# A change to a kernel

A Trainium2 kernel in raw Bass. Each change is traced through the code before it is run; then its result is given, and at the end why.

## The inputs

From the reference program:

~~~python
D_MODEL = 1024
BATCH = 1
SEQ = 256
DEPTH = 2
DEC_BATCH = 8
DEC_SEQ = 1
PAST_LEN = 1024
PAGE_SIZE = 128
N_EVEN = (DEPTH + 1) // 2
N_ODD = DEPTH // 2
MIX_WIDTH = D_MODEL
CONV_CH = MIX_WIDTH // 2
CONV_GROUPS = 8
CONV_W = 3
SGU_CH = MIX_WIDTH // 2
SGU_GROUPS = 4
SGU_GROUP_CH = SGU_CH // SGU_GROUPS
CHUNK = 128
N_HEADS = 16
HEAD_DIM = MIX_WIDTH // N_HEADS
N_KV_HEADS = 4
GROUP = N_HEADS // N_KV_HEADS
ROPE_DIM = HEAD_DIM // 4
ROPE_THETA = 500000.0
IDX_HEADS = 8
IDX_DIM = 64
IDX_ROPE_DIM = IDX_DIM // 4
TOPK_MAX = 256
Q_BLOCK = 64
D_FF = 256 * ((8 * D_MODEL // 3 + 255) // 256)
N_EXPERTS = 8
TOP_K = 2
D_EXPERT = D_MODEL
ALPHA = (2 * DEPTH) ** 0.25
BETA = (8 * DEPTH) ** -0.25
LN_EPS = 1e-5
EVEN_IN = 3 * CONV_CH + 2 * SGU_CH
EVEN_SPLITS = [CONV_CH, 2 * CONV_CH, 3 * CONV_CH, 3 * CONV_CH + SGU_CH]
Q_END = N_HEADS * HEAD_DIM
K_END = Q_END + N_KV_HEADS * HEAD_DIM
V_END = K_END + N_KV_HEADS * HEAD_DIM
QI_END = V_END + IDX_HEADS * IDX_DIM
~~~

The reference program's inputs, by name, type and shape:

~~~text
x_prompt: float32 [1, 256, 1024]
x_sample: float32 [8, 1, 1024]
cache_k: float32 [1, 80, 128, 4, 64]
cache_v: float32 [1, 80, 128, 4, 64]
cache_kidx: float32 [1, 80, 128, 64]
state_conv: float32 [1, 8, 2, 512]
page_table: int32 [8, 8]
ln1_g: float32 [2, 1024]
ln1_b: float32 [2, 1024]
ln2_g: float32 [2, 1024]
ln2_b: float32 [2, 1024]
w_in_even: float32 [1, 1024, 2560]
conv_w: float32 [1, 3, 512]
sgu_ln_g: float32 [1, 512]
sgu_ln_b: float32 [1, 512]
sgu_w: float32 [1, 4, 128, 128]
sgu_b: float32 [1, 4, 128]
w_out_even: float32 [1, 1024, 1024]
ffn_w1: float32 [1, 1024, 2816]
ffn_w3: float32 [1, 1024, 2816]
ffn_w2: float32 [1, 2816, 1024]
w_in_odd: float32 [1, 1024, 2120]
w_out_odd: float32 [1, 1024, 1024]
router_w: float32 [1, 1024, 8]
router_b: float32 [1, 8]
moe_w1: float32 [1, 8, 1024, 1024]
moe_w3: float32 [1, 8, 1024, 1024]
moe_w2: float32 [1, 8, 1024, 1024]
~~~

## The kernel

This version passes the check below. Parts that the changes do not touch are left out, as marked.

~~~python
from contextlib import ExitStack
import numpy as np
import concourse.bass as bass
from concourse import mybir
F32 = mybir.dt.float32
I32 = mybir.dt.int32
U32 = mybir.dt.uint32
ALU = mybir.AluOpType
ACT = mybir.ActivationFunctionType
AX = mybir.AxisListType.X
P = 128
D = 1024
KD = D // P
TP, TS = 256, 8
T = TP + TS
CH = 512
# ... lines 17 to 19 left out
CAP = 96
# ... lines 21 to 35 left out
QI, KI, KK, VV, QQ = 0, 4, 5, 7, 9
ROPED = [QI, QI + 1, QI + 2, QI + 3, KI, KK, KK + 1] + [QQ + c for c in range(KD)]
class Count:
    def __init__(self, sem):
        self.sem, self.base, self.k, self.phase = sem, 0, 0, 0
    def inc(self, ins, by=1):
        ins.then_inc(self.sem, by)
# ... lines 43 to 51 left out
def build(nc, x_cols, cache_k, cache_v, cache_kidx, state_conv, state_cols, vec_cols, page_table,
# ... lines 53 to 57 left out
    with ctx:
# ... lines 59 to 61 left out
        def sem(name):
            return ctx.enter_context(nc.semaphore(name))
# ... lines 64 to 68 left out
        hT = sb("hT", [P, KF, T])
        yT = sb("yT", [P, KD, T])
# ... lines 71 to 73 left out
        rope = sb("rope", [P, 2, T])
# ... lines 75 to 78 left out
        mean = sb("mean", [P, T])
        var = sb("var", [P, T])
        rstd = sb("rstd", [P, T])
        silu = sb("silu", [P, 2, T])
        eps = sb("eps", [P, 1])
# ... lines 84 to 89 left out
        ktv = sb("ktv", [P, 2, 512])
# ... lines 91 to 103 left out
        gate = sb("gate", [P, 4, 3])
# ... lines 105 to 121 left out
        stat = fin[:].rearrange("p t c -> p (t c)")
        mx8p = sb("mx8p", [P, 8])
        ident = square[:, 0, :]
        rot = square[:, 1, :]
        swap = square[:, 2, :]
        before = square[:, 3, :]
        all1 = square[:, 4, :]
        ps = [ctx.enter_context(nc.psum_tensor(f"ps{i}", [P, 512], F32)) for i in range(8)]
# ... lines 130 to 142 left out
        S = [scr[:, 2048 + 1024 * i:3072 + 1024 * i].rearrange("p (u h s) -> p u h s", u=2, h=2) for i in range(2)]
        PT = [scr[:, a:a + 1024] for a in (4096, 5120, 0)]
# ... lines 145 to 148 left out
        qw = cache[:, 1088:1856].rearrange("p (j b w) -> p j b w", j=2, b=TS)
# ... lines 150 to 187 left out
        olast = flat(yT)[0:CAP, 0:D]
        orow = flat(yT)[:, 0:1024].rearrange("p (t n) -> p t n", t=4)
# ... lines 190 to 201 left out
        bnp = mean[:, 0:144].rearrange("p (t c) -> p t c", t=3)
        mv = var[:, 0:6].rearrange("p (t a) -> p t a", t=3)
        tstd, tscale, nmean, nbias = rstd[:, 0:3], rstd[:, 4:7], rstd[:, 8:11], rstd[:, 12:15]
        lsb = silu[:, 0, :]
        gbc = [flat(sqT)[:, D * a:D * a + D] for a in range(2)]
        res = scr[:, :].rearrange("p (t k d) -> p t k d", t=3, k=2)
        silug = silu[:].rearrange("p a t -> p (a t)")[:, 0:512].rearrange("p (a n) -> p a n", a=2)
# ... lines 209 to 217 left out
        group_free = sem("group_free")
# ... lines 219 to 221 left out
        fold_done, hid_done, biased = sem("fold_done"), sem("hid_done"), sem("biased")
# ... lines 223 to 225 left out
        vt_done, vt_copied = sem("vt_done"), sem("vt_copied")
        z_done, z_t, z_copied = sem("z_done"), sem("z_t"), sem("z_copied")
        rot_done, roped, cosd = sem("rot_done"), sem("roped"), sem("cosd")
        tok_t, tok_copied = sem("tok_t"), sem("tok_copied")
# ... lines 230 to 236 stand in the diff
        page_in = [sem(f"page_in{i}") for i in range(2)]
        page_stored = [sem(f"page_stored{i}") for i in range(2)]
        wrow_done, prep_done, qi_ready, wm_done = sem("wrow_done"), sem("prep_done"), sem("qi_ready"), sem("wm_done")
        sdots_done, srel_done, sscore_done, x_copied = sem("sdots_done"), sem("srel_done"), sem("sscore_done"), sem("x_copied")
        ge_done, tally_done, key_read = sem("ge_done"), sem("tally_done"), sem("key_read")
        qw_done = sem("qw_done")
        k_in = [sem(f"k_in{i}") for i in range(2)]
        v_in = [sem(f"v_in{i}") for i in range(2)]
        k_mm = sem("k_mm")
# ... lines 246 to 274 left out
        G_MIX = G_EIN + 16
        G_EOUT = G_MIX + 8
        G_UP = G_EOUT + KD
        G_DOWN = G_UP + 2 * KF
        G_OIN = G_DOWN + KD
# ... lines 280 to 297 left out
        def _(sp):
# ... lines 299 to 351 left out
            for i in range(2):
                sp.wait_ge(page_stored[i], 16 * NPG * TS // 2)
# ... lines 354 to 367 left out
            sp.wait_ge(group_done, G_OIN)
            sp.dma_start(yT[:, 0:2, :].rearrange("p c t -> p (c t)")[:, 0:512], c_mask[:, 0:512]).then_inc(mask_in, 16)
# ... lines 370 to 373 left out
            sp.wait_ge(group_done, G_OIN + 4)
# ... lines 375 to 383 left out
            def load_expert(s, e, i):
                if s < 4:
                    for w, src in enumerate((moe_w1[0], moe_w3[0])):
                        rows = src[bass.ds(e, 1), 256 * s:256 * s + 256, :]
                        load(home(s, i), moe_slab(s, i)[:, :, w, :], rows.rearrange("e (k p) n -> p (e k) n", p=P))
                else:
                    rows = moe_w2[0][bass.ds(e, 1), CH * (s - 4):CH * (s - 4) + CH, :]
# ... lines 391 to 405 left out
            sp.wait_ge(group_done, G_OIN + 14)
            load_keys(1)
            load_keys(3)
            sp.wait_ge(group_done, G_OIN + 18)
# ... lines 410 to 413 left out
            sp.dma_start(kv(k_p), ktv[:, :, 0:256]).then_inc(kv_stored, 16)
            sp.dma_start(kv(v_p), ktv[:, :, 256:512]).then_inc(kv_stored, 16)
# ... lines 416 to 453 left out
        def _(pool):
# ... lines 455 to 460 left out
            pool.memset(eps[:], EPS).then_inc(pool_consts, 1)
            n = 0
            for dst, src in ((vec[:], vec_cols), (wsT, sgu_w), (stT, state_cols),
                             (flat(hT)[:, 0:512], sgu_b.rearrange("l g i -> l (g i)").to_broadcast([P, 512])),
                             (str_, state_conv[0].rearrange("b w c -> (b w) c")),
                             (w00[:, 0, :], sgu_w[0:1, :, 0].to_broadcast([P, 4])),
                             (w00[:, 1, :], sgu_b[0, :, 0:1].rearrange("g a -> a g").to_broadcast([P, 4]))):
# ... lines 468 to 475 left out
            pool.dma_start(rope[:], c_rope.rearrange("a p t -> p a t")).then_inc(idx_in, 16)
# ... lines 477 to 481 left out
            for pg in range(NPG):
                src = page_table[:, pg:pg + 1].rearrange("b a -> a b").to_broadcast([16, TS])
# ... lines 484 to 493 left out
            def gather_v(b):
                pool.indirect_dma_start(out=vraw[b], out_offset=None, in_=vrows,
                                        in_offset=off(0, b)).then_inc(v_in[b % 2], 16)
            def cosine(q, group):
                if q < 4:
                    pool.wait_ge(biased, 4)
                else:
                    pool.wait_ge(group_free, G_OIN + group + 1)
# ... lines 502 to 508 stand in the diff
                                        in_offset=off(0, b)).then_inc(ki_in, 16)
            gather_page(0)
            pool.wait_ge(ki_in, 16 * TS)
# ... lines 512 to 518 left out
            for b in range(TS):
                if b + 1 < TS:
# ... lines 521 to 527 left out
                                   ).then_inc(page_stored[b % 2], 16)
            for q in range(5):
                cosine(q, q)
            for q in range(5, 7):
# ... lines 532 to 541 stand in the diff
            for a, v in enumerate((ln1_g, ln1_b)):
                pool.dma_start(gbc[a], v[1:2, :].to_broadcast([P, D])).then_inc(gb_in, 16)
            pool.wait_ge(rows_cleared, 16)
            pool.wait_ge(rowk_ready, 1)
# ... lines 546 to 555 left out
            for a, v in enumerate((ln2_g, ln2_b)):
                for j in range(4):
                    pool.dma_start(lgb[32 * j:32 * j + 32, a, :],
                                   v[1:2, 256 * j:256 * j + 256].to_broadcast([32, 256])).then_inc(gb_in, 16)
            def rows_of(i, n):
                return r_rows[rows_at(i):rows_at(i) + n, :] if isinstance(i, int) else r_rows[bass.ds(rows_at(i), n), :]
            def one_pass(i, nt, fetch=CAP):
# ... lines 563 to 565 left out
                rows = rows_of(i, 32 * nt).rearrange("(t p) n -> p t n", p=32)
                for j in range(4):
                    pool.dma_start(rows[:, :, 256 * j:256 * j + 256],
# ... lines 569 to 588 left out
        def _(pe):
# ... lines 590 to 593 left out
                loads[s].k += by
                pe.wait_ge(slab_in[s], loads[s].base + loads[s].k)
            def bank():
                g = done.base + done.k
# ... lines 598 to 607 stand in the diff
                    mm = pe.matmul(out, lhs(k), rhs(k), start=(k == 0), stop=(k == n - 1))
                done.inc(mm)
            def stats(c, n, src, sq, ready):
                if c == 0 and got[0]:
                    pe.wait_ge(var_done, got[0])
                pe.wait_ge(*ready)
# ... lines 614 to 621 left out
            def strips(c, src, ready):
                if c == 1:
                    pe.wait_ge(var_done, got[0])
                pe.wait_ge(*ready)
# ... lines 626 to 632 left out
            def totals():
# ... lines 634 to 636 left out
                pe.matmul(ps[4][:, 0:T], strip[:, 0:1].to_broadcast([P, P]), var[:], start=True, stop=True)
                pe.matmul(ps[5][:, 0:T], strip[:, 1:2].to_broadcast([P, P]), var[:], start=True,
                          stop=True).then_inc(stats_done, 1)
            def opening(blocks, raw, scaled, g0, scaled0):
                for i, lhs in enumerate(blocks):
                    out = bank()[:, 0:T + 2]
                    for k in range(KD):
                        if i == 0:
                            if k == KD - 2:
                                strips(KD - 1, raw, (group_free, g0 + KD))
# ... lines 647 to 651 left out
            def turn_rows(c):
                pe.wait_ge(group_free, G_OOUT + c + 1)
# ... lines 654 to 666 left out
            for n, s in enumerate(S_EIN[0:4]):
                for j in range(4):
# ... lines 669 to 672 left out
                    ready = (lambda k: (x_in[k // 2], 32)) if n == 0 and j == 0 else None
# ... lines 674 to 707 left out
            for n, sl in enumerate(S_EOUT):
                arrived(sl)
                for j in range(4):
                    c = 4 * n + j
                    ready = (lambda k: (group_free, G_MIX + k + 1)) if c == 0 else None
                    group(lambda k: slab(sl, KD, 512)[:, mixed[k], P * j:P * j + P], lambda k: y(mixed[k]), KD,
                          ready=ready)
                    if c == 0:
                        tails()
                    if c in (2, 4, 6):
                        strips(c - 1, rT, (group_free, G_EOUT + c))
            def up(s, by=32, first=False):
                arrived(s, by)
                for j in range(2):
                    for a, v in enumerate(up_views(s)):
                        ready = (lambda k: (x_ready, 4 + k + 1)) if first and j == 0 and a == 0 else None
                        group(lambda k: v[:, k, P * j:P * j + P], lambda k: rT[:, k, :], KD, ready=ready)
# ... lines 725 to 734 left out
            for i in range(2):
                for pair in range(2):
# ... lines 737 to 739 left out
                    for j in range(2):
                        c = 4 * i + 2 * pair + j
                        first = (lambda k: (group_free, G_UP + 2 * k + 2)) if c == 0 else None
                        group(lambda k: slab(pr[k // 11], 11, 256)[:, k % 11, P * j:P * j + P],
                              lambda k: hT[:, k, :], KF, ready=first)
                        if c in (2, 4, 6):
                            strips(c - 1, xT, (group_free, G_DOWN + c))
                        if c == 1:
                            pe.wait_ge(wr_copied, 1)
            pe.wait_ge(idx_in, 16 * 15)
# ... lines 750 to 765 stand in the diff
                out = ps[7][:, 288 + s:289 + s]
                pe.matmul(out, bdiag, sst[:, 1:2], start=True, stop=True).then_inc(tally_done, 1)
            def dots(u):
                t, c0 = u // 2, 2 * (u % 2)
                L = P * (t + 1)
                for half in range(2):
                    if u:
                        pe.wait_ge(rel_done, 2 * (u - 1) + half + 1)
                    for c in range(2):
                        mm = pe.matmul(ps[5 + half][:, 256 * c:256 * c + L],
                                       hT[64 * half:64 * half + 64, QI + c0 + c, P * t:P * t + P],
                                       hT[64 * half:64 * half + 64, KI, 0:L], start=True, stop=True)
                    mm.then_inc(dots_done, 1)
            wqi, wkk, wq = slab(5, KD, 512), slab(1, KD, 512), [slab(2, KD, 512), slab(3, KD, 512)]
# ... lines 780 to 783 left out
            oin(kiw, 0, ready=lambda k: (x_ready, 4 + KD + k + 1))
            rotate(QI, 0)
            oin(kiw, 1, m=8, mid=lambda: rotate(QI + 1, 1))
            arrived(1)
            oin(wkk, 0, mid=lambda: rotate(QI + 2, 2))
            rotate(QI + 3, 3)
            oin(wkk, 1, mid=lambda: rotate(KI, 4))
            pe.wait_ge(group_free, G_OIN + 6)
# ... lines 792 to 795 left out
            pe.wait_ge(roped, 4)
            pe.matmul(ps[7][:, 0:32].rearrange("p (c b) -> p c b", c=4), swap, hT[:, QI:QI + 4, TP:T],
                      start=True, stop=True).then_inc(prep_done, 1)
            oin(wkk, 2, mid=lambda: rotate(KK, 6))
            pe.wait_ge(roped, 5)
            dots(0)
            oin(wkk, 3, mid=lambda: rotate(KK + 1, 7))
            dots(1)
            def sample_dots():
# ... lines 805 to 812 left out
                for half in range(2):
                    for j in range(4):
                        mm = pe.matmul(ps[7][32 * j:32 * j + 32, 256 + 8 * half:264 + 8 * half],
                                       qiB[0:64, 4 * half + j, :], hT[0:64, KI, TP:T], start=True, stop=True)
# ... lines 817 to 824 left out
                    mm = pe.matmul(ps[7][:, 272:280], wm[:, 2 * half, :], relB[:, 1024 + 8 * half:1032 + 8 * half],
                                   start=(half == 0), stop=(half == 1))
                mm.then_inc(sscore_done, 1)
# ... lines 828 to 834 stand in the diff
                    dots(2 + i)
                if i == 2:
# ... lines 837 to 844 stand in the diff
                    pe.wait_ge(x_copied, 3)
                    for t in range(2):
                        for c in range(4):
                            mm = pe.transpose(ps[5 + t][:, P * c:P * c + P], hT[:, KK + c, P * t:P * t + P], ident)
                    mm.then_inc(tok_t, 1)
                if i == 7:
                    pe.wait_ge(tok_copied, 2)
                    for c in range(4):
                        pe.transpose(ps[5][0:8, P * c:P * c + P], hT[:, KK + c, TP:T], ident)
# ... lines 854 to 859 stand in the diff
                pe.wait_ge(qw_done, 1)
                for par in range(2):
                    for jj in range(2):
                        for j in range(4):
                            mm = pe.matmul(ps[6][32 * j:32 * j + 32, 0:8],
                                           qw[:, jj, 2 * j + par, 16 - 16 * par:48 - 16 * par], hT[:, KK + jj, TP:T],
                                           start=(par == 0 and jj == 0), stop=(par == 1 and jj == 1))
                mm.then_inc(own_done, 1)
            def k_logits(par, hf):
                if hf == 0:
                    pe.wait_ge(k_in[par], 64)
                for jj in range(2):
                    for j in range(4):
                        mm = pe.matmul(ps[2 + hf][32 * j:32 * j + 32, :].rearrange("p (g t) -> p g t", g=4),
                                       qw[:, jj, 2 * j + par, 16 - 16 * par:48 - 16 * par],
                                       KT[2 * j + par][:, 4 * hf:4 * hf + 4, jj, :],
                                       start=(par == 0 and jj == 0), stop=(par == 1 and jj == 1))
                mm.then_inc(k_mm, 2)
            def logits(u):
                t, c0 = u // 4, 2 * (u % 4)
                L = P * (t + 1)
                for half in range(2):
# ... lines 882 to 884 left out
                    for c in range(2):
                        mm = pe.matmul(out[:, 256 * c:256 * c + L],
                                       hT[64 * half:64 * half + 64, QQ + c0 + c, P * t:P * t + P],
                                       hT[64 * half:64 * half + 64, KK + c0 // 4, 0:L], start=True, stop=True)
                    mm.then_inc(lg_done, 1)
# ... lines 890 to 896 stand in the diff
                    pe.wait_ge(own_read, 1)
                for k in range(nb):
                    for c in range(2):
                        mm = pe.transpose(ps[6][:, P * (2 * k + c):P * (2 * k + c) + P],
                                          S[u % 2][:, half, c, P * k:P * k + P], ident)
                mm.then_inc(pt_done, 1)
            def values(u):
                t, c0 = u // 4, 2 * (u % 4)
                nb = t + 1
                pe.wait_ge(pt_copied, 2 * u + 2)
                if u:
                    pe.wait_ge(o_copied, u)
                else:
                    pe.wait_ge(key_read, 7)
# ... lines 911 to 924 stand in the diff
                for r in range(RUN):
                    for j in range(4):
                        pe.matmul(ps[2 + par][32 * j:32 * j + 32, 0:256], PTs[:, r, 32 * j:32 * j + 32],
                                  vraw[2 * j + par][:, 256 * r:256 * r + 256], start=(r == 0), stop=False)
                pe.wait_ge(spt_copied, 3)
                pe.matmul(ps[2 + par][:, 0:256], PTs[0:8, 8, :], kvs[0:8, 256:512],
                          start=False, stop=True).then_inc(sv_done, 1)
            pe.wait_ge(group_free, G_OOUT)
            pe.wait_ge(roped, len(ROPED))
            pe.wait_ge(tok_copied, 5)
# ... lines 935 to 945 stand in the diff
                    values(u - 1)
                else:
                    k_logits(1, 0)
                probs_t(u, 1)
# ... lines 950 to 956 stand in the diff
                        for r in range(4):
                            mm = pe.transpose(ps[2 + a][:, P * r:P * r + P], SS[:, 4 * a + r:1024:RUN], ident)
                    mm.then_inc(spt_done, 1)
                if u == 5:
                    pe.wait_ge(spt_copied, 2)
                    pe.transpose(ps[3][0:8, 0:P], SS[:, 1024:1032], ident).then_inc(spt_done, 1)
# ... lines 963 to 965 left out
            for par in range(2):
                pe.wait_ge(om_done, par + 1)
            for j in range(2):
                for par in range(2):
                    mm = pe.matmul(ps[2][:, 32 * j:32 * j + 32], om[par][:, P * j:P * j + P], pickq,
                                   start=(par == 0), stop=(par == 1))
# ... lines 972 to 974 left out
            for n, sl in enumerate(S_OOUT):
                arrived(sl, 64)
                for j in range(4):
                    c = 4 * n + j
                    ready = (lambda k: (o_copied, 7 if k < 6 else 8)) if c == 0 else None
                    group(lambda k: slab(sl, KD, 512)[:, k, P * j:P * j + P], y, KD, ready=ready)
# ... lines 981 to 986 left out
            def keep_busy(n):
                for _ in range(n):
                    pe.matmul(ps[2][:, :], ident, square[:, 1:5, :].rearrange("p a q -> p (a q)"), start=True, stop=True)
# ... lines 990 to 1158 left out
        def _(act):
# ... lines 1160 to 1162 left out
            def squares(n, src, ready):
                for c in range(n):
                    act.wait_ge(ready[0], ready[1] + c + 1)
                    act.activation(sqT[:, c, :], src[:, c, :], ACT.Square).then_inc(sq_done, 1)
            def open_norm(raw, scaled, g0, g, b):
                act.mul(scaled[:, :, T], vec[:, g:g + KD], -1.0)
                act.copy(scaled[:, :, T + 1], vec[:, b:b + KD])
                for c in range(KD):
                    act.wait_ge(group_free, g0 + c + 1)
# ... lines 1172 to 1174 left out
            def norm(n, dst, src, g, b, between=None):
                norms[0] += 1
                act.wait_ge(var_done, norms[0])
                act.activation(rstd[:], var[:], ACT.Sqrt, bias=eps[:, 0:1]).then_inc(std_done, 1)
# ... lines 1179 to 1185 left out
            def silus(m):
# ... lines 1187 to 1194 left out
                else:
                    act.wait_ge(group_free, G_UP + 2 * m - 2)
                act.activation(silu[:, m % 2, :], ps[(G_UP + 2 * m) % NB][:, 0:T], ACT.Silu).then_inc(silu_done, 1)
# ... lines 1198 to 1212 left out
            def bias_qi(i):
                act.wait_ge(fold_done, 4 + i + 1)
                act.activation(hT[:, QI + i, :], hT[:, QI + i, :], ACT.Identity,
                               bias=fc[:, 2 * i + 1:2 * i + 2]).then_inc(biased, 1)
# ... lines 1217 to 1219 left out
            def evac(i, dst):
                act.wait_ge(group_done, G_OIN + i + 1)
                act.copy(dst, ps[(G_OIN + i) % NB][:, 0:T]).then_inc(group_free, 1)
            def relus(u):
                L = P * (u // 2 + 1)
                for half in range(2):
# ... lines 1226 to 1230 left out
                    act.activation(rel[half][:, :, 0:L], src, ACT.Relu, scale=0.125).then_inc(rel_done, 1)
            act.wait_ge(group_free, G_OIN + 4)
            evac(4, hT[:, KI, :])
            act.wait_ge(group_done, G_OIN + 6)
            act.mul(wiT, ps[(G_OIN + 5) % NB][0:8, 0:T], 8.0 ** -0.5).then_inc(group_free, 1)
# ... lines 1236 to 1244 left out
            for i in range(KD):
                act.wait_ge(group_done, G_OIN + 10 + i + 1)
                act.mul(hT[:, QQ + i, :], ps[(G_OIN + 10 + i) % NB][:, 0:T], 0.125).then_inc(group_free, 1)
# ... lines 1248 to 1260 left out
                if i == 6:
                    act.wait_ge(tok_t, 1)
                    for t in range(2):
                        act.copy(ktv[:, t, :], ps[5 + t][:, :]).then_inc(tok_copied, 1)
# ... lines 1265 to 1269 left out
            def exps(u, half):
                L = P * (u // 4 + 1)
                act.wait_ge(lg_read, 2 * u + half + 1)
                for c in range(2):
                    col = 4 * (u % 4) + 2 * c + half
                    row_ = S[u % 2][:, half, c, 0:L]
                    ins = act.activation(row_, row_, ACT.Exp, bias=stat[:, col:col + 1],
                                         accum_out=stat[:, 16 + col:17 + col])
                ins.then_inc(exp_done, 1)
            def probs_by_key(u, half):
# ... lines 1280 to 1283 left out
                    act.wait_ge(o_done, (v - 3) // 2 + 1)
                act.copy(PT[v % 3][:, 0:n], ps[6][:, 0:n]).then_inc(pt_copied, 1)
            def heads_out(u):
# ... lines 1287 to 1293 stand in the diff
            exps(0, 1)
            for u in range(8):
                probs_by_key(u, 0)
# ... lines 1297 to 1303 left out
                if u == 3:
                    act.wait_ge(smax_done, 1)
                    act.activation(SS, SS, ACT.Exp, bias=sst[:, 2:3], accum_out=sst[:, 3:4]).then_inc(sexp_done, 1)
# ... lines 1307 to 1315 left out
            act.activation(tstd, eps[:, 0:1].to_broadcast([P, 3]), ACT.Sqrt)
# ... lines 1317 to 1325 left out
            act.activation(tstd, mv[:, :, 1], ACT.Sqrt, bias=eps[:, 0:1]).then_inc(tstd_done, 1)
# ... lines 1327 to 1337 left out
            act.activation(gate[:, 1, :], gate[:, 0, :], ACT.Exp).then_inc(gate_e, 1)
# ... lines 1339 to 1375 left out
            for t in range(2):
                act.wait_ge(fvar, t + 1)
                act.activation(fin[:, t, 14:15], fin[:, t, 13:14], ACT.Sqrt, bias=eps[:, 0:1]).then_inc(fstd, 1)
            act.wait_ge(fvar, 3)
            act.activation(lfin[:, 10:11], lfin[:, 9:10], ACT.Sqrt, scale=-1.0, bias=eps[:, 0:1]).then_inc(fstd, 1)
        @block.vector
        def _(dve):
# ... lines 1383 to 1388 left out
            def link(ins):
                dve.wait_ge(dchain, chain.inc(ins))
# ... lines 1391 to 1403 left out
            def fold_b(dst):
                dve.wait_ge(group_free, free.k)
                V.tensor_tensor(dst, dst, rstd[:], ALU.mult).then_inc(fold_done, 1)
# ... lines 1407 to 1410 left out
            def open_norm(src, first, step):
                parts[0] += 1
                dve.wait_ge(strips_done, parts[0])
                V.tensor_copy(var[:], ps[4][:, 0:T]).then_inc(part_done, 1)
# ... lines 1415 to 1418 left out
                V.tensor_tensor(var[:], ps[5][:, 0:T], var[:], ALU.subtract).then_inc(var_done, 1)
                fold_a(0, first)
                less = lambda c: mark(V.tensor_tensor(src[:, c, :], src[:, c, :], mean[:], ALU.subtract))
                at = [less(0), less(1)]
# ... lines 1423 to 1425 left out
                for c in range(KD):
                    if c + 2 < KD:
                        at.append(less(c + 2))
                    dve.wait_ge(dchain, at[c])
                    V.tensor_tensor(src[:, c, :], src[:, c, :], rstd[:], ALU.mult).then_inc(centred, 1)
                    step(c)
            def norm(n, src):
# ... lines 1433 to 1441 left out
                at = [mark(V.tensor_tensor(src[:, 0, :], src[:, 0, :], mean[:], ALU.subtract))]
                for c in range(n):
                    if c + 1 < n:
                        at.append(mark(V.tensor_tensor(src[:, c + 1, :], src[:, c + 1, :], mean[:], ALU.subtract)))
                    dve.wait_ge(dchain, at[c])
                    V.tensor_tensor(src[:, c, :], src[:, c, :], rstd[:], ALU.mult).then_inc(centred, 1)
            V.memset(silu[:], 0.0).then_inc(zeros_ready, 1)
            link(V.memset(strip[:], 0.0))
            for row in range(4):
                ins = V.memset(strip[32 * row:32 * row + 1, row % 2:row % 2 + 1], 1.0)
            ins.then_inc(strip_ready, 1)
# ... lines 1453 to 1473 left out
            dve.wait_ge(group_free, free.k)
            w_ = lambda j, c: vec[:, V_CW + 4 * j + c:V_CW + 4 * j + c + 1]
            for c in range(4):
# ... lines 1477 to 1479 left out
                dve.wait_ge(group_free, free.k)
# ... lines 1481 to 1494 left out
            for t in range(2):
                ins = V.tensor_copy(vtok[:, t, :], ps[6 + t][:, :])
            ins.then_inc(vt_copied, 1)
            dve.wait_ge(x_ready, 4)
            for mix, g in MIX_ORDER:
# ... lines 1500 to 1502 left out
                else:
# ... lines 1504 to 1510 left out
                    dve.wait_ge(group_free, free.k)
# ... lines 1512 to 1517 left out
            def open_hidden(m):
                dve.wait_ge(silu_done, m + 1)
                dve.wait_ge(fold_done, folds[0])
                V.scalar_tensor_tensor(out=hT[:, m, :], in0=hT[:, m, :], scalar=fc[:, 4 * m + 3:4 * m + 4],
                                       in1=silu[:, m, :], op0=ALU.add, op1=ALU.mult).then_inc(hid_done, 1)
            def up_step(c):
                if c == 3:
                    fold(1, hT[:, 0, :])
                if c == 5:
                    fold(2, silu[:, 1, :])
# ... lines 1528 to 1532 left out
            open_norm(rT, silu[:, 0, :], up_step)
            def hidden(m, dst):
                filled(1)
                b = ps[(free.phase + free.k + 1) % NB]
                free.inc(V.tensor_tensor(dst, silu[:, m % 2, :], b[:, 0:T], ALU.mult), 2)
# ... lines 1538 to 1552 left out
            free.k += 14
            lo, hi = slice(0, 64), slice(64, P)
            ropes = [0]
            def turn():
# ... lines 1557 to 1565 stand in the diff
            link(V.memset(cache[:, 1088:1856], 0.0))
            turn()
            turn()
            dve.wait_ge(group_free, G_OIN + 6)
            V.tensor_copy(wrow.rearrange("h (b q) -> h b q", b=8),
                          wiT[:, TP:T].unsqueeze(2).to_broadcast([8, 8, 16])).then_inc(wrow_done, 1)
# ... lines 1572 to 1575 left out
            raw = hT[:, QI:QI + 4, TP:T]
            swp = ps[7][:, 0:32].rearrange("p (c b) -> p c b", c=4)
            V.tensor_copy(qv[lo, 0, 0], raw[lo])
            V.tensor_copy(qv[hi, 1, 1], raw[hi])
            V.tensor_copy(qv[lo, 0, 1], swp[lo])
            V.tensor_copy(qv[hi, 1, 0], swp[hi]).then_inc(qi_ready, 1)
            dve.wait_ge(mask_in, 48)
            link(V.tensor_copy(wit[:], ps[7][:, 192:208].rearrange("p (t h) -> p t h", t=2)))
            V.tensor_tensor(wm, ps[7][:, 64:192].unsqueeze(1).to_broadcast([P, 4, P]), maskw,
                            ALU.mult).then_inc(wm_done, 1)
            def weigh(u):
                t, c0 = u // 2, 2 * (u % 2)
                L = P * (t + 1)
                if u == 0:
                    dve.wait_ge(sc_clear, 2)
                for half in range(2):
                    v = 2 * u + half
                    dve.wait_ge(rel_done, v + 1)
                    for c in range(2):
                        wgt = wit[:, t, 2 * (c0 + c) + half:2 * (c0 + c) + half + 1]
                        ins = V.scalar_tensor_tensor(out=sc[:, t, 0:L], in0=rel[half][:, c, 0:L], scalar=wgt,
                                                     in1=sc[:, t, 0:L], op0=ALU.mult, op1=ALU.add)
                        if c == 0:
                            link(ins)
                    ins.then_inc(rel_used, 1)
                    dve.wait_ge(rel_used, v + 1)
            def select(t, rounds):
                L = P * (t + 1)
                dst = work[:, t, 0:L]
                for i in rounds:
                    src = dst if i else sc[:, t, 0:L]
                    link(V.max(out=mx8p[:], in_=src))
                    link(V.match_replace(out=dst, in_to_replace=mx8p[:], in_values=src, imm_value=TAKEN))
                if i == TOPK_P // 8 - 1:
                    link(V.scalar_tensor_tensor(out=dst, in0=dst, scalar=TAKEN / 2, in1=tri[:, 256 - L:256],
                                                op0=ALU.is_gt, op1=ALU.max))
            kx, ki, kt = key[:, 0:1], key[:, 1:2], key[:, 2:3]
            junk = SS
            def radix(s):
                thr = kt.bitcast(F32) if s else thr0
                link(V.tensor_scalar(SS, X, thr, 0.0, ALU.is_ge, ALU.add, accum_out=sst[:, 0:1]))
                V.tensor_scalar(sst[:, 1:2], sst[:, 0:1], lim, None, ALU.is_ge).then_inc(ge_done, 1)
            def refine(s):
                dve.wait_ge(tally_done, s + 1)
                b = ps[7][:, 288 + s:289 + s]
                if s == 0:
                    link(V.tensor_scalar(ki, b, -1.0, None, ALU.add))
                    link(V.tensor_scalar(ki, ki, 28, None, ALU.logical_shift_left))
                    link(V.tensor_scalar(kt, ki, 31, 0x7FFFFFFF, ALU.arith_shift_right, ALU.bitwise_and))
                    link(V.scalar_tensor_tensor(out=kx, in0=kt, scalar=-1, in1=ki, op0=ALU.bitwise_xor,
                                                op1=ALU.bitwise_xor))
                else:
                    V.tensor_scalar(ki, b, -1.0, float(1 << (28 - 4 * s)), ALU.add, ALU.mult).then_inc(key_read, 1)
                    dve.wait_ge(key_read, s)
                    link(V.tensor_tensor(kx, kx, ki, ALU.bitwise_xor))
                if s < 7:
                    link(V.tensor_tensor(kt, kx, digit[:, s + 1:s + 2], ALU.bitwise_xor))
            turn()
            weigh(0)
            turn()
            weigh(1)
# ... lines 1637 to 1667 stand in the diff
                if u >= 2:
                    dve.wait_ge(pt_done, 2 * (u - 1))
                for half in range(2):
                    dve.wait_ge(lg_done, 2 * u + half + 1)
                    dst = S[u % 2][:, half, :, 0:L]
                    src = ps[(4, 0)[u % 2] + half]
                    col = 4 * (u % 4) + half
                    link(V.scalar_tensor_tensor(
                        out=dst, in0=work[:, t:t + 1, 0:L].to_broadcast([P, 2, L]), scalar=NEG,
                        in1=src[:, :].rearrange("p (c s) -> p c s", c=2)[:, :, 0:L],
                        op0=ALU.mult, op1=ALU.add))
# ... lines 1679 to 1720 stand in the diff
                        mark(V.scalar_tensor_tensor(out=SS[:, 512 * a:512 * a + 512], in0=X[:, 512 * a:512 * a + 512],
                                                    scalar=NEG, in1=ps[2 + a][:, :], op0=ALU.mult, op1=ALU.add))
                    link(V.scalar_tensor_tensor(out=SS[:, 1024:1032], in0=X[:, 1024:1032], scalar=NEG,
                                                in1=own, op0=ALU.mult, op1=ALU.add))
                    V.tensor_reduce(out=sst[:, 2:3], in_=SS, axis=AX, op=ALU.max, negate=True).then_inc(smax_done, 1)
                if u == 5:
                    dve.wait_ge(sexp_done, 1)
                    link(V.reciprocal(sst[:, 3:4], sst[:, 3:4]))
# ... lines 1729 to 1733 left out
            V.scalar_tensor_tensor(out=om[1], in0=ps[3][:, 0:256], scalar=sst[:, 3:4],
                                   in1=hmask[1], op0=ALU.mult, op1=ALU.mult).then_inc(om_done, 1)
            dve.wait_ge(so_t, 1)
            for j in range(2):
# ... lines 1738 to 1744 stand in the diff
                    m = P if t < 2 else 8
                    ins = V.bn_stats(bnp[0:m, t, 6 * c:6 * c + 6], xrow[0:m, t, P * c:P * c + P])
                ins.then_inc(part_read, 1)
            link(V.memset(var[:, 0:6], 1.0))
# ... lines 1749 to 1767 left out
            link(V.reciprocal(tscale, tstd))
# ... lines 1769 to 1777 left out
            V.tensor_tensor(gate[:, 0, :], top[:, :, 1], top[:, :, 0], ALU.subtract).then_inc(route_in, 1)
# ... lines 1779 to 1782 left out
            wide = lambda a: a.unsqueeze(2).to_broadcast([P, 3, 8])
            io = iota8.unsqueeze(1).to_broadcast([P, 3, 8])
# ... lines 1785 to 1793 left out
            V.tensor_tensor(sel, iotac[:].unsqueeze(1).to_broadcast([P, 3, CAP]),
                            place[:, :, 0:1].to_broadcast([P, 3, CAP]), ALU.is_equal).then_inc(sel_ready, 1)
# ... lines 1796 to 1831 left out
            for k in range(2):
                link(V.tensor_tensor(tmp8b[:], tmp8[:], choice[:, k], ALU.mult))
                link(V.tensor_reduce(out=rowf[:, k, :], in_=tmp8b[:], axis=AX, op=ALU.add))
                ins = V.tensor_copy(rowk[:, :, k], rowf[:, k, :])
            ins.then_inc(rowk_ready, 1)
            def rows_by_channel(banks, base, cap):
                for a in range(2):
                    dve.wait_ge(xq_t, base + a + 1)
                    for c in range(4 * a, 4 * a + 4):
                        ins = V.tensor_scalar(xgT[:, cap * c:cap * c + cap], ps[banks[a]][:, cap * (c % 4):cap * (c % 4) + cap],
                                              vec[:, V_LN1G + 8 + c:V_LN1G + 9 + c], vec[:, V_LN1B + 8 + c:V_LN1B + 9 + c],
                                              ALU.mult, ALU.add)
                    ins.then_inc(xq_copied, 1)
# ... lines 1845 to 1860 left out
            for c in range(KD):
                ins = V.tensor_scalar(xgT[:, CAP * c:CAP * c + CAP].rearrange("p (u s) -> p u s", u=3),
# ... lines 1863 to 1865 left out
                if c % 4 == 3:
                    ins.then_inc(xq_copied, 1)
# ... lines 1868 to 1914 left out
            then = lambda ins: dve.wait_ge(tchain, tail.inc(ins))
            def own(t):
# ... lines 1917 to 1922 left out
            def centre(t):
                dve.wait_ge(sum_done, 1 + 2 * t)
                for h in range(2):
                    ins = V.bn_stats(fin[:, t, 6 * h:6 * h + 6], ps[2 * t + h][:, :])
# ... lines 1927 to 1965 left out
def constants():
# ... lines 1967 to 1978 left out
    rope = np.zeros((2, P, T), np.float32)
    rope[0] = 1.0
# ... lines 1981 to 1990 left out
    for half in range(2):
        for e in range(2):
            own = (row[:, None] % 32 // 8 == e) & (row[None, :] // 16 == 4 * half + row[:, None] // 32)
# ... lines 1994 to 2003 left out
    for par in range(2):
# ... lines 2005 to 2021 left out
def kernel(**inputs):
# ... lines 2023 to 2026 left out
    rows = np.concatenate([given["x_prompt"][0], given["x_sample"][:, 0]], 0)
# ... lines 2028 to 2047 left out
~~~

## The check

Each version is built for the chip and then run in the instruction-level simulator with its race detector on. The run must end, and the outputs must be finite and agree with the reference within bounds. A version can fail by a data race, a semaphore race, a deadlock, NaN or inf, wrong values, a read of memory that it has not written, or a refusal by the build. The simulator fills memory that was never written with NaN and refuses most reads of bytes that still belong to an earlier tile. The race detector takes semaphore waits and drains, with what follows from them, as order. Queue order serves between TensorE's matmuls and transposes, except in the row-tile case below; on another engine it does not order a compute instruction's write after an earlier compute instruction's read, whatever the distance. It also counts as data races, when nothing orders them, two engines on one PSUM bank and 32-partition quadrant, reads included; two matmuls from different row tiles of one tiling mode into one bank and quadrant; and two Pool instructions in which different Q7 cores both read or both write the same 16 partitions, the cores being counted from each operand's start partition. A wait on an engine's compute instruction covers its earlier compute instructions. Most reads of SBUF or PSUM bytes last written under another tensor's name are refused, padding included.

## Change 1, to the kernel above

~~~diff
--- before.py
+++ after.py
@@ -230,7 +230,7 @@
         dots_done, rel_done, rel_used = sem("dots_done"), sem("rel_done"), sem("rel_used")
         sc_clear = sem("sc_clear")
         lg_done, lg_read, exp_done = sem("lg_done"), sem("lg_read"), sem("exp_done")
-        rs_done, o_moved, own_done, own_read = sem("rs_done"), sem("o_moved"), sem("own_done"), sem("own_read")
+        rs_done, scaled_done, own_done, own_read = sem("rs_done"), sem("scaled_done"), sem("own_done"), sem("own_read")
         pt_done, pt_copied, o_done, o_copied = sem("pt_done"), sem("pt_copied"), sem("o_done"), sem("o_copied")
         idx_done, mask_in, kiw_in = sem("idx_done"), sem("mask_in"), sem("kiw_in")
         ki_in, ki_stored, kit_in = sem("ki_in"), sem("ki_stored"), sem("kit_in")
@@ -502,7 +502,8 @@
                 if q >= 2:
                     pool.wait_ge(roped, q - 1)
                 n = ROPED[q]
-                pool.tensor_tensor((mean, rstd)[q % 2][:], hT[:, n, :], rope[:, 0, :], ALU.mult).then_inc(cosd, 1)
+                pool.tensor_tensor((mean, rstd)[q % 2][:], hT[:, n, :], rope[:, 0, :], ALU.mult)
+                pool.tensor_tensor(silu[:, q % 2, :], hT[:, n, :], rope[:, 1, :], ALU.mult).then_inc(cosd, 1)
             pool.wait_ge(group_free, G_EOUT)
             for b in range(TS):
                 pool.indirect_dma_start(out=kiraw[:, b], out_offset=None, in_=kirows,
@@ -532,10 +533,30 @@
                 cosine(q, q + 1)
             for q in range(7, 15):
                 cosine(q, q + 3)
-            for par in range(2):
-                pool.wait_ge(k_mm, 4 * par + 4)
-                for b in range(par, TS, 2):
-                    gather_v(b)
+            def scale_probs(u, half):
+                t = u // 4
+                L = P * (t + 1)
+                col = 32 + 4 * (u % 4) + half
+                row_ = S[u % 2][:, half, :, 0:L]
+                pool.wait_ge(rs_done, 2 * u + half + 1)
+                pool.tensor_tensor(row_, row_, stat[:, col:col + 3:2].unsqueeze(2).to_broadcast([P, 2, L]),
+                                   ALU.mult).then_inc(scaled_done, 1)
+            pool.wait_ge(roped, len(ROPED))
+            for j in range(2):
+                q = hT[:, QQ + 4 * j:QQ + 4 * j + 4, TP:T].rearrange("p x b -> p b x")
+                for half in range(2):
+                    at = slice(16 + 8 * j + 4 * half, 20 + 8 * j + 4 * half)
+                    rows = slice(64 * half, 64 * half + 64)
+                    ins = pool.tensor_copy(qw[rows, j, :, at], q[rows])
+            ins.then_inc(qw_done, 1)
+            pool.wait_ge(qw_done, 1)
+            for u in range(8):
+                for half in range(2):
+                    scale_probs(u, half)
+                    if u < 4:
+                        b = 4 * (u % 2) + 2 * half + u // 2
+                        pool.wait_ge(k_mm, 4 * (u // 2) + 4)
+                        gather_v(b)
             pool.wait_ge(so_done, 1)
             for a, v in enumerate((ln2_g, ln2_b)):
                 pool.dma_start(cache[:, D * a:D * a + D], v[1:2, :].to_broadcast([P, D])).then_inc(gb_in, 16)
@@ -598,10 +619,10 @@
                 if done.phase + done.k >= NB:
                     pe.wait_ge(group_free, g - (NB - 1))
                 return ps[(done.phase + done.k) % NB]
-            def group(lhs, rhs, n, m=P, ready=None, mid=None):
+            def group(lhs, rhs, n, m=P, ready=None, mid=None, at=4):
                 out = bank()[0:m, 0:T]
                 for k in range(n):
-                    if mid and k == n // 2:
+                    if mid and k == at:
                         mid()
                     if ready:
                         pe.wait_ge(*ready(k))
@@ -750,16 +771,13 @@
             turned = []
             def rotate(n, g):
                 q = len(turned)
-                if q < 4:
-                    pe.wait_ge(biased, q + 1)
-                else:
-                    pe.wait_ge(group_free, G_OIN + g + 1)
+                pe.wait_ge(cosd, q + 1)
                 if q:
                     pe.wait_ge(roped, q)
-                pe.matmul(ps[4][:, 0:T], rot, hT[:, n, :], start=True, stop=True).then_inc(rot_done, 1)
+                pe.matmul(ps[4][:, 0:T], rot, silu[:, q % 2, :], start=True, stop=True).then_inc(rot_done, 1)
                 turned.append(n)
-            def oin(w, j, m=P, ready=None, mid=None):
-                group(lambda k: w[:, k, P * j:P * j + m], x, KD, m=m, ready=ready, mid=mid)
+            def oin(w, j, m=P, ready=None, mid=None, at=4):
+                group(lambda k: w[:, k, P * j:P * j + m], x, KD, m=m, ready=ready, mid=mid, at=at)
             def tally(s):
                 pe.wait_ge(ge_done, s + 1)
                 pe.wait_ge(mask_in, 48)
@@ -828,7 +846,9 @@
             for i in range(KD):
                 if i % 4 == 0:
                     arrived(2 + i // 4, 128)
-                oin(wq[i // 4], i % 4, mid=(lambda: tally(2 * i - 10)) if i > 4 else None)
+                oin(wq[i // 4], i % 4, mid=(lambda: tally(i - 4)) if i > 5 else None, at=(6, 4)[i % 2])
+                if i in (4, 5):
+                    tally(i - 4)
                 if i:
                     rotate(QQ + i - 1, 10 + i - 1)
                 if i < 2:
@@ -837,8 +857,6 @@
                     sample_dots()
                 if i == 3:
                     sample_scores()
-                if i in (5, 6):
-                    tally(2 * i - 9)
                 if i == 6:
                     pe.wait_ge(roped, 7)
                     pe.wait_ge(group_free, G_OIN + 10)
@@ -854,6 +872,7 @@
                     for t in range(2):
                         pe.transpose(ps[6][:, 64 * t:64 * t + 64], hT[0:64, KI, P * t:P * t + P], square[0:64, 0, 0:64])
                     pe.transpose(ps[6][0:8, 128:192], hT[0:64, KI, TP:T], square[0:64, 0, 0:64]).then_inc(tok_t, 1)
+            tally(4)
             rotate(QQ + 7, 17)
             assert turned == ROPED, turned
             def own_logits():
@@ -890,7 +909,7 @@
             def probs_t(u, half):
                 nb = u // 4 + 1
                 v = 2 * u + half
-                pe.wait_ge(exp_done, v + 1)
+                pe.wait_ge(scaled_done, v + 1)
                 if v:
                     pe.wait_ge(pt_copied, v)
                 else:
@@ -911,14 +930,8 @@
                 for k in range(nb):
                     for half in range(2):
                         head = 2 * (c0 // 4) + half
-                        pe.matmul(ps[7][64 * half:64 * half + 64, 0:256], ktv[:, k, 256 + 64 * head:320 + 64 * head],
-                                  PT[(2 * u + half) % 3][:, 256 * k:256 * k + 256], start=(k == 0), stop=(k == nb - 1))
-                pe.wait_ge(rs_done, u + 1)
-                for c in range(2):
-                    for half in range(2):
-                        col = 32 + 4 * (u % 4) + 2 * c + half
-                        mm = pe.matmul(ps[7][64 * half:64 * half + 64, 256 + P * c:256 + P * c + P],
-                                       stat[:, col:col + 1].to_broadcast([P, 64]), ident, start=True, stop=True)
+                        mm = pe.matmul(ps[7][64 * half:64 * half + 64, 0:256], ktv[:, k, 256 + 64 * head:320 + 64 * head],
+                                       PT[(2 * u + half) % 3][:, 256 * k:256 * k + 256], start=(k == 0), stop=(k == nb - 1))
                 mm.then_inc(o_done, 1)
             def sample_values(par):
                 pe.wait_ge(v_in[par], 64)
@@ -935,11 +948,9 @@
             logits(0)
             logits(1)
             own_logits()
+            k_logits(0, 0)
             tally(5)
-            k_logits(0, 0)
-            tally(6)
             k_logits(0, 1)
-            tally(7)
             for u in range(8):
                 probs_t(u, 0)
                 if u:
@@ -950,7 +961,9 @@
                 if u < 6:
                     logits(u + 2)
                 if u == 0:
+                    tally(6)
                     k_logits(1, 1)
+                    tally(7)
                 if u == 4:
                     pe.wait_ge(sexp_done, 1)
                     for a in range(2):
@@ -1287,7 +1300,8 @@
                 t, c0 = u // 4, 2 * (u % 4)
                 act.wait_ge(o_done, u + 1)
                 act.copy(yT[:, c0:c0 + 2, P * t:P * t + P],
-                         ps[7][:, 0:256].rearrange("p (c q) -> p c q", c=2)).then_inc(o_moved, 1)
+                         ps[7][:, 0:256].rearrange("p (c q) -> p c q", c=2)).then_inc(o_copied, 1)
+            act.activation(gate[:, 3, :], eps[:, 0:1].to_broadcast([P, 3]), ACT.Exp)
             act.wait_ge(even_stored, 16 * 3)
             act.wait_ge(state_stored, 16)
             exps(0, 0)
@@ -1557,9 +1571,7 @@
                 q = ropes[0]
                 n = ROPED[q]
                 dve.wait_ge(rot_done, q + 1)
-                link(V.tensor_tensor(var[:], ps[4][:, 0:T], rope[:, 1, :], ALU.mult))
-                dve.wait_ge(cosd, q + 1)
-                V.tensor_tensor(hT[:, n, :], (mean, rstd)[q % 2][:], var[:], ALU.add).then_inc(roped, 1)
+                V.tensor_tensor(hT[:, n, :], ps[4][:, 0:T], (mean, rstd)[q % 2][:], ALU.add).then_inc(roped, 1)
                 ropes[0] += 1
             link(V.memset(qiB[:], 0.0))
             dve.wait_ge(page_stored[0], 16 * NPG * TS // 2)
@@ -1637,31 +1649,20 @@
             for i in range(1, KD + 1):
                 if i < 3:
                     weigh(1 + i)
-                if i in (6, 7):
-                    refine(2 * i - 11)
-                    radix(2 * i - 10)
                 turn()
                 if i < 4:
                     select(0, (range(0, 2), range(2, 4), range(4, 8))[i - 1])
-                if 2 <= i < 4:
-                    select(1, (range(0, 3), range(3, 6))[i - 2])
-                if i == 4:
-                    select(1, range(6, 7))
+                if i == 2:
+                    select(1, range(0, 3))
+                if i == 3:
                     dve.wait_ge(x_copied, 3)
                     link(V.tensor_tensor(X[:, 1024:1032], X[:, 1024:1032], dmask, ALU.add))
                     radix(0)
-                if i == 5:
-                    select(1, range(7, 8))
-                if 5 <= i < 8:
-                    refine(2 * i - 10)
-                    radix(2 * i - 9)
-            dve.wait_ge(roped, len(ROPED))
-            for j in range(2):
-                q = hT[:, QQ + 4 * j:QQ + 4 * j + 4, TP:T].rearrange("p x b -> p b x")
-                for half, rows in ((0, lo), (1, hi)):
-                    at = slice(16 + 8 * j + 4 * half, 20 + 8 * j + 4 * half)
-                    ins = V.tensor_copy(qw[rows, j, :, at], q[rows])
-            ins.then_inc(qw_done, 1)
+                if 4 <= i < 8:
+                    refine(i - 4)
+                    radix(i - 3)
+                if 4 <= i < 6:
+                    select(1, (range(3, 5), range(5, 8))[i - 4])
             def masked_logits(u):
                 t = u // 4
                 L = P * (t + 1)
@@ -1679,42 +1680,40 @@
                     V.tensor_reduce(out=stat[:, col:col + 3:2], in_=dst, axis=AX, op=ALU.max,
                                     negate=True).then_inc(lg_read, 1)
             def shares(u):
-                dve.wait_ge(exp_done, 2 * u + 2)
-                col = 4 * (u % 4)
-                V.reciprocal(stat[:, 32 + col:36 + col], stat[:, 16 + col:20 + col]).then_inc(rs_done, 1)
-            def heads(u):
-                t, c0 = u // 4, 2 * (u % 4)
-                dve.wait_ge(o_moved, u + 1)
-                V.tensor_tensor(yT[:, c0:c0 + 2, P * t:P * t + P], yT[:, c0:c0 + 2, P * t:P * t + P],
-                                ps[7][:, 256:512].rearrange("p (c q) -> p c q", c=2), ALU.mult).then_inc(o_copied, 1)
+                for half in range(2):
+                    dve.wait_ge(exp_done, 2 * u + half + 1)
+                    col = 4 * (u % 4) + half
+                    V.reciprocal(stat[:, 32 + col:35 + col:2], stat[:, 16 + col:19 + col:2]).then_inc(rs_done, 1)
             kth = kx.bitcast(F32)
             own = top[:, 0, :]
             masked_logits(0)
+            refine(4)
+            radix(5)
+            masked_logits(1)
+            shares(0)
+            dve.wait_ge(own_done, 1)
+            V.tensor_copy(own, ps[6][:, 0:8]).then_inc(own_read, 1)
             refine(5)
             radix(6)
-            masked_logits(1)
-            refine(6)
-            radix(7)
-            dve.wait_ge(own_done, 1)
-            V.tensor_copy(own, ps[6][:, 0:8]).then_inc(own_read, 1)
-            refine(7)
             for u in range(8):
-                shares(u)
-                if u:
-                    heads(u - 1)
                 if u < 6:
                     masked_logits(u + 2)
+                if u < 7:
+                    shares(u + 1)
                 if u == 0:
+                    refine(6)
+                    radix(7)
+                if u == 1:
+                    refine(7)
                     link(V.tensor_scalar(eqk, X, kth, 0.0, ALU.is_equal, ALU.add, accum_out=sst[:, 4:5]))
-                if u == 1:
+                if u == 2:
                     link(V.tensor_tensor_scan(junk, eqk, eqk, 0.0, ALU.add, ALU.bypass))
-                if u == 2:
                     link(V.tensor_scalar(X, X, kth, 0.0, ALU.is_lt, ALU.add, accum_out=sst[:, 6:7]))
                     link(V.scalar_tensor_tensor(out=sst[:, 4:5], in0=sst[:, 4:5], scalar=float(TOPK_S - 1032),
                                                 in1=sst[:, 6:7], op0=ALU.add, op1=ALU.add))
+                if u == 3:
                     link(V.scalar_tensor_tensor(out=eqk, in0=junk, scalar=sst[:, 4:5], in1=eqk,
                                                 op0=ALU.is_gt, op1=ALU.mult))
-                if u == 3:
                     link(V.tensor_tensor(X, X, eqk, ALU.add))
                     dve.wait_ge(k_mm, 8)
                     for a in range(2):
@@ -1738,7 +1737,6 @@
                 ins = V.tensor_copy(yT[:, 4 * j:4 * j + 4, TP:T],
                                     ps[2][:, 32 * j:32 * j + 32].rearrange("p (b g) -> p g b", b=8))
             ins.then_inc(so_done, 1)
-            heads(7)
             def part(c):
                 dve.wait_ge(xt_copied, c + 1)
                 for t in range(3):
~~~

### Trace

1. The hunks in order.
 - Semaphores: `o_moved` goes, `scaled_done` comes.
 - Pool `cosine`: a second product, into `silu[:, q % 2, :]`; `cosd` moves to it.
 - Pool: the value gathers are spread out; new `scale_probs` (on `S`, `stat`, `rs_done`, `scaled_done`); the `qw` copies arrive from Vector.
 - PE `group`/`oin`: an `at` index for `mid`.
 - PE `rotate`: waits `cosd`, reads `silu`. Tallies are reordered in the Q loop, with `tally(4)` after it.
 - PE `probs_t`: waits `scaled_done`. `values`: the broadcast matmuls into ps[7] 256:512 and the `rs_done` wait go.
 - PE before and in the `u` loop: `tally(5)` between the `k_logits`; `tally(6)` and `tally(7)` in `u == 0`.
 - ACT: `heads_out` increments `o_copied`; an extra Exp into `gate[:, 3, :]`.
 - Vector: `turn` adds ps[4] to `mean`/`rstd`; radix, refine and select are rescheduled; `shares` is per half; `heads` goes; the `u` loop is reordered.

2. Rotation. `rotate` waits `cosd` q+1. Pool is in order, and `cosine(q)` waits `biased` 4 or `group_free`, then `roped` q-1. For q=0, `cosd` 1 needs only `biased` 4. For q=4, it needs `group_free` G_OIN+5 and `roped` 3; PE has already issued group 4. For q=7, group 10 is freed from the i=0 trip and PE rotates it at i=1. For q=14, group 17 is issued before `rotate(QQ + 7, 17)`. No cycle there. Could `turn` overwrite `hT[:, n, :]` while Pool reads it? `rot_done` q+1 follows PE's wait on `cosd` q+1, which covers both Pool products. `silu[q % 2]` is rewritten only after `roped` q-1, hence after rotation q-2. These close. Moving the sine before `rot` is equal only if paired rows carry the same sine; the rows that fill `rope[1]` and `rot` are left out.

3. Tallies in the Q loop. Vector has `radix(0)` at i=3, then `refine(i - 4)`, `radix(i - 3)` for i=4..7. PE has `tally(0)` at i=4 after the group, `tally(1)` at i=5, `tally(2)` in group 6, `tally(3)` in group 7, `tally(4)` after the loop. Does any tally precede its digit's source? `tally(2)` needs `ge_done` 3 from Vector's i=5, whose `turn` needs the rotation issued in PE's i=5. `tally(4)` needs `ge_done` 5 from Vector's i=7, whose rotation QQ+6 is in PE's i=7. Both are available. `radix(0)` needs `x_copied` 3; its ACT producer is left out. On the printed lines no cycle is shown.

4. `qw` copies on Pool. SBUF to SBUF, 64-partition halves starting at 0 or 64, legal for Pool. The zeroing `V.memset(cache[:, 1088:1856], 0.0)` precedes Vector's first `turn`, so `roped` 15 covers it. PE's `own_logits` waits `qw_done` 1, on the last copy.

5. `scale_probs` indices. `exps` puts sums in 16 + 4(u%4) + 2c + half. The new `shares` takes `16 + col:19 + col:2`, two columns for c=0,1, and writes 32+col and 34+col. Pool broadcasts `stat[:, col:col + 3:2]` over L, giving [P,2,L] against `S[u % 2][:, half, :, 0:L]`. Shapes agree. `rs_done` rises by 2 per u, and the wait is `2 * u + half + 1`. For reuse at u=4, `shares(4)` runs after `masked_logits(5)`, which waits `pt_done` 8, hence `scaled_done` 8, so Pool's read for u=0 is over. Closed.

6. Value gathers. u=0: b=0,2; u=1: b=4,6, with `k_mm` 4. u=2: b=1,3; u=3: b=5,7, with `k_mm` 8. Each parity gets four gathers, matching `v_in` 64. Closed.

7. The first trip of the `u` loop. Before it PE issues `logits(0)`, `logits(1)`, `own_logits`, `k_logits(0, 0)`, `tally(5)`, `k_logits(0, 1)`. Vector does `masked_logits(0)`, `refine(4)`, `radix(5)`, `masked_logits(1)`, `shares(0)`, the own copy, `refine(5)`, `radix(6)`. `tally(4)` and `tally(5)` supply both refines.
 PE u=0: `probs_t(0, 0)`, `k_logits(1, 0)`, `probs_t(0, 1)`, `logits(2)`, `tally(6)`, `k_logits(1, 1)`, `tally(7)`. Vector u=0: `masked_logits(2)` (needs `pt_done` 2 and `lg_done` 5, 6), `shares(1)`, `refine(6)`, `radix(7)`. `tally(7)` waits `ge_done` 8 from `radix(7)`, whose inputs PE has already issued. This trip can finish.

8. The second trip. `key_read` is incremented in `refine(s)` only for s≥1, once each: `.then_inc(key_read, 1)` followed by `dve.wait_ge(key_read, s)`. After `refine(6)` it holds 6. Only `refine(7)` brings 7.
 PE u=1: `probs_t(1, 0)`, then `values(u - 1)` = `values(0)`. Its unchanged branch reads
 `if u: pe.wait_ge(o_copied, u)` / `else: pe.wait_ge(key_read, 7)`.
 With u=0 inside it, PE waits for 7. Still behind it in PE's program are `probs_t(1, 1)` and `logits(3)`.
 Vector u=1: first `masked_logits(u + 2)` = `masked_logits(3)`, then `shares(2)`, then `if u == 1: refine(7)`.

9. Can Vector pass `masked_logits(3)`? It waits `pt_done` 2*(3-1) = 4. PE increments that once per `probs_t`: v=0, 1, 2 give 3 before `values(0)`. The fourth is `probs_t(1, 1)`, behind the blocked wait. It also waits `lg_done` 7 and 8, from `logits(3)`, equally behind. So Vector waits for PE and PE waits for `refine(7)` on Vector.

10. Does another engine break this? `pt_done` and `lg_done` are raised by PE's transposes and logits in the printed lines. `key_read` is raised in `refine`, whose own waits `key_read, s` fix the count at 6 here. In the old order `refine(7)` stood before the loop, so the wait in `values(0)` was satisfiable; the move took it behind PE's later work. The cycle holds on every schedule.

11. Remaining places. `heads_out` now raises `o_copied` after its read of ps[7], which still guards the next `values`. The extra Exp fills three columns of `gate[:, 3, :]` from `eps`. The `mm` in `values` is now the last value matmul, so `o_done` is attached correctly. None of these frees PE.

12. Ranking. The certain fault is the cycle at u=1: PE at `key_read` 7, Vector at `pt_done` 4. The unprinted sine symmetry and `x_copied` producer are only possible concerns, and wrong values would need a run that ends. Forecast: the run stops in a deadlock.

Verdict before the run: it deadlocks (chance of passing: 3 in 100).

### Result

The version deadlocked.

~~~text
DeadlockException: Deadlock detected!
simulate(): machine quiescent with 15 timeline(s) still parked — deadlock:
  Core 0: PE waits for DVE, DVE waits for PE.
  The program has branches, so an instruction said to be still to come may never run.
  Core 0: PE is stuck at I-2458 (Matmult, kernel.py:933): key_read (Sem178) is 6 and must be >= 7. DVE I-5557 (TensorScalarPtr, kernel.py:1640) would add 1, but comes 7 instructions after I-5544, where DVE is stuck.
  Core 0: DVE is stuck at I-5544 (EventSemaphore, just before kernel.py:1676): pt_done (Sem154) is 3 and must be >= 4. PE I-2463 (Matmult, kernel.py:919) would add 1, but comes 4 instructions after I-2458, where PE is stuck; 12 more instructions would add to it.
  Core 0: ACT is stuck at I-4618 (TensorCopy, kernel.py:1302): o_done (Sem156) is 0 and must be >= 1. PE I-2459 (Matmult, kernel.py:933) would add 1, but comes 1 instruction after I-2458, where PE is stuck; 7 more instructions would add to it.
  Core 0: PL is stuck at I-807 (TensorTensor, kernel.py:542): rs_done (Sem150) is 4 and must be >= 5. DVE I-5553 (Reciprocal, kernel.py:1686) would add 1, but comes 5 instructions after I-5544, where DVE is stuck; 11 more instructions would add to
~~~

## Trying a fix

Steps 8 to 10 found it: PE holds at `key_read` 6 of 7 in `values(0)`, DVE at `pt_done` 3 of 4 in `masked_logits(3)`. The wait protects bank `ps[7]`, so `refine(7)` must move ahead, into Vector's `u == 0`.

~~~diff
--- before.py
+++ after.py
@@ -1704,6 +1704,6 @@
                     refine(6)
                     radix(7)
+                    refine(7)
                 if u == 1:
-                    refine(7)
                     link(V.tensor_scalar(eqk, X, kth, 0.0, ALU.is_equal, ALU.add, accum_out=sst[:, 4:5]))
                 if u == 2:
~~~

`refine(7)` needs `tally_done` 8; PE issues `tally(7)` in its own `u == 0`, after `radix(7)` gives `ge_done` 8, so `key_read` reaches 7 before either engine enters trip 1. Counts and `ps[7]` protection stay unchanged. The remaining risk is a fault the stop hid: `shares(4)` now precedes `smax_done`, which needs ACT's left-out `exps(4, 1)` before its `smax_done` wait, and the final values were never compared. Both look likely sound. Chance of passing: 83 in 100.

The patched version passed the check.

The run confirms that the cycle is gone and the values agree; the patched version was not run on a chip. The patch cures the fault. Vector gives up reaching `masked_logits(3)` before `tally(7)` is answered. "must move ahead, into Vector's `u == 0`" is too strong: written ahead of `masked_logits(u + 2)` in trip 1, `refine(7)` would stand at the same point of Vector's unrolled stream. "before either engine enters trip 1" is false for PE, which can issue `probs_t(1, 0)` earlier. The ACT order was guessed, since the lines that place `exps(4, 1)` are left out.

## Why change 1 failed

The deciding rule comes from the code: two in-order instruction streams each wait for an increment that stands later in the other. Before the change, `refine(7)` stood ahead of Vector's `u` loop, so the wait in `values(0)` depended on nothing behind it in PE's stream. The Trainium skill's "Debugging Trainium Hangs" names unsatisfiable semaphore waits as a cause of hangs, so a chip would hang too (not run).

The trace in hindsight. Steps 8 and 9 decided it, and both hold: the message gives the `key_read` and `pt_done` counts that they derive. Step 7 holds as well, and the repair rests on it: all that `refine(7)` needs from PE is issued by the end of PE's trip 0.

Step 2 left the sine symmetry to unprinted rows of `rot` and `rope`, and step 3 left the `x_copied` producer open. Both lie unchanged in the patched version, so the check settles them: the values agree and no cycle forms there.

To carry over. When a semaphore-raising step is moved later in one engine's stream, find every wait on another engine that needs its increment, and check that nothing the step now stands behind needs an instruction that comes after that wait.
